# A change to a kernel

A Trainium2 kernel in raw Bass. Each change is traced through the code before it is run; then its result is given, and at the end why.

## The inputs

From the reference program:

~~~python
D_MODEL = 1024
BATCH = 1
SEQ = 256
DEPTH = 2
MEM_LEN = 256
XA_HEADS = 4
XA_HEAD_DIM = D_MODEL // XA_HEADS
D_FF = 256 * ((8 * D_MODEL // 3 + 255) // 256)
BRANCH_W = D_MODEL // 2
S5_GROUP = 16
S5_GROUPS = BRANCH_W // S5_GROUP
S5_STATE = 64
LRU_HEADS = 8
LRU_HEAD_DIM = BRANCH_W // LRU_HEADS
LRU_CONV = 4
LRU_C = 8.0
RW_HEAD_DIM = 64
RW_HEADS = BRANCH_W // RW_HEAD_DIM
RW_DECAY_RANK = 64
RW_A_RANK = 64
RW_GATE_RANK = 128
RW_COLS = 3 * BRANCH_W + RW_DECAY_RANK + RW_A_RANK + RW_GATE_RANK
N_BRANCH = 3
IN_COLS = BRANCH_W + 2 * BRANCH_W + RW_COLS + N_BRANCH * D_MODEL
IN_SPLITS = [BRANCH_W, 2 * BRANCH_W, 3 * BRANCH_W, 3 * BRANCH_W + RW_COLS]
RW_SPLITS = [BRANCH_W, 2 * BRANCH_W, 3 * BRANCH_W, 3 * BRANCH_W + RW_DECAY_RANK,
             3 * BRANCH_W + RW_DECAY_RANK + RW_A_RANK]
ALPHA = (2 * DEPTH) ** 0.25
BETA = (8 * DEPTH) ** -0.25
LN_EPS = 1e-5
RW_GN_EPS = 64e-5
kernel_name = "hybrid_s5_rglru_rwkv7_deepnorm_trunk"
~~~

The reference program's inputs, by name, type and shape:

~~~text
x: float32 [1, 256, 1024]
mem: float32 [1, 256, 1024]
ffn1_wg: float32 [2, 1024, 2816]
ffn1_wu: float32 [2, 1024, 2816]
ffn1_wd: float32 [2, 2816, 1024]
ln1_g: float32 [2, 1024]
ln1_b: float32 [2, 1024]
w_in: float32 [2, 1024, 6400]
s5_lam_re: float32 [2, 32, 64]
s5_lam_im: float32 [2, 32, 64]
s5_log_dt: float32 [2, 32]
s5_b_re: float32 [2, 32, 64, 16]
s5_b_im: float32 [2, 32, 64, 16]
s5_c_re: float32 [2, 32, 16, 64]
s5_c_im: float32 [2, 32, 16, 64]
s5_d: float32 [2, 512]
s5_glu_w1: float32 [2, 512, 1024]
s5_glu_w2: float32 [2, 512, 1024]
lru_conv_w: float32 [2, 4, 512]
lru_conv_b: float32 [2, 512]
lru_wa: float32 [2, 8, 64, 64]
lru_ba: float32 [2, 512]
lru_wx: float32 [2, 8, 64, 64]
lru_bx: float32 [2, 512]
lru_lambda: float32 [2, 512]
lru_w_out: float32 [2, 512, 1024]
rw_mu: float32 [2, 1792]
rw_w0: float32 [2, 512]
rw_w_up: float32 [2, 64, 512]
rw_a0: float32 [2, 512]
rw_a_up: float32 [2, 64, 512]
rw_g_up: float32 [2, 128, 512]
rw_k_k: float32 [2, 512]
rw_k_a: float32 [2, 512]
rw_r_k: float32 [2, 8, 64]
rw_ln_g: float32 [2, 512]
rw_ln_b: float32 [2, 512]
rw_w_out: float32 [2, 512, 1024]
mix_w_out: float32 [2, 1024, 1024]
ln2_g: float32 [2, 1024]
ln2_b: float32 [2, 1024]
xa_wq: float32 [2, 1024, 1024]
xa_wkv: float32 [2, 1024, 2048]
xa_wo: float32 [2, 1024, 1024]
ln3_g: float32 [2, 1024]
ln3_b: float32 [2, 1024]
ffn2_wg: float32 [2, 1024, 2816]
ffn2_wu: float32 [2, 1024, 2816]
ffn2_wd: float32 [2, 2816, 1024]
ln4_g: float32 [2, 1024]
ln4_b: float32 [2, 1024]
~~~

## The kernel

This version passes the check below. Parts that the changes do not touch are left out, as marked.

~~~python
from contextlib import ExitStack
import concourse.bass as bass
import numpy as np
from concourse import mybir
ALU = mybir.AluOpType
ACT = mybir.ActivationFunctionType
AX = mybir.AxisListType
F32 = mybir.dt.float32
F32R = mybir.dt.float32r
P = 128
D = 1024
T = 256
M = 256
L = 2
F = 2816
W = 512
NF = F // P
ND = D // P
NW = W // P
NT = T // P
# ... lines 21 to 24 left out
XH = 4
# ... lines 26 to 28 left out
ALPHA = (2 * L) ** 0.25
# ... lines 30 to 49 left out
    at, where = start, {}
# ... lines 51 to 57 left out
def constants():
# ... lines 59 to 76 left out
    put("cols", np.array([np.pi / 2, 1e-12, GN_EPS, -0.5, LN_EPS / ALPHA ** 2, 1.0, 0.0, 0.0], np.float32)[None, :])
    return c
def ffn_items(i):
    out = []
    for j in range(NF // 2):
# ... lines 82 to 89 stand in the diff
def plan():
    zs = [("z", j) for j in (0, 1, 6, 7, 8, 9, 10, 11, 12, 2, 3, 4, 5)]
    mid = [("gate", j) for j in range(4)] + [("w1", 0), ("w2", 0), ("w1", 1), ("w2", 1)]
# ... lines 93 to 113 stand in the diff
ROTA = [(x, b) for x in PLAN for b in range(BANKS_OF.get(x[0], 0))]
ROTA_AT = {x: n for n, x in enumerate(ROTA)}
ZORD = [x[1] for x in PLAN if x[0] == "z"]
def trunk(nc, io, consts, out):
    with ExitStack() as ctx:
# ... lines 119 to 128 left out
        per_layer, layer = {}, [0]
        def sem(name, n=None):
            s = nc.alloc_semaphore(name)
            per_layer[s.name] = n
            return s
        def at(s, n):
            return s, layer[0] * per_layer[s.name] + n
# ... lines 136 to 168 left out
        HALF_PI, TINY, GNE, NEG_HALF, LNE, ONE, ZERO = (ccol(k) for k in range(7))
        ident = const("ident")
        def pc(name, k=0, n=1):
            a = (PCOL_A if name in PCOL_A else PCOL_B)[name][0]
            return pcol[:, a + k:a + k + n]
        xtok = view(xtok_t, 0, NT, D)
        xT = [view(xTh_t, 0, ND, T), view(xTl_t, 0, ND, T)]
# ... lines 176 to 181 left out
        oT = [rounded("oT_hi", a_at, 4096, ND, T), rounded("oT_lo", w_at, 8192, ND, T)]
# ... lines 183 to 187 left out
        memT = [rounded("memT_hi", r_at, 0, ND, M), rounded("memT_lo", r_at, 2048, ND, M)]
# ... lines 189 to 199 left out
        b_bd = [view(reg_z, 1024 + 512 * i, NW, P) for i in range(2)]
        c_bd = [view(reg_z, 2048 + 512 * i, NW, P) for i in range(2)]
# ... lines 202 to 220 left out
        xf = view(work, 6144, ND, T)
# ... lines 222 to 238 left out
        stats = [small_cols(f"stats{t}", 12) for t in range(NT)]
        mv = [small_cols(f"mv{t}", 2) for t in range(NT)]
        vare = [small_cols(f"vare{t}", 1) for t in range(NT)]
        nbias = [small_cols(f"nbias{t}", 1) for t in range(NT)]
        rstd = [small_cols(f"rstd{t}", 1) for t in range(NT)]
# ... lines 244 to 252 left out
        banks = [ctx.enter_context(nc.psum_tensor(f"bank{b}", [P, 512], F32)) for b in range(8)]
        def bank(b, *dims):
            names = "abcd"[:len(dims)]
            if len(dims) <= 1:
                return banks[b][:, :]
            return banks[b][:, :].rearrange(f"p ({' '.join(names)}) -> p {' '.join(names)}",
                                            **{x: d for x, d in zip(names[1:], dims[1:])})
        def rota(kind, j, b=0):
            return ROTA_AT[((kind, j), b)] % 4
# ... lines 262 to 270 left out
        s_piece = sem("piece_multiplied", len(PIECES))
        s_hi = sem("weights_hi")
        s_lo = {"dve": sem("weights_lo_dve"), "pool": sem("weights_lo_pool")}
        s_hh = sem("hidden_hi", NF)
        s_hl = sem("hidden_lo", NF)
        s_xTp = sem("xT_lo_from_pool", 8)
# ... lines 277 to 286 left out
        s_silu = sem("silu_done", NF)
        s_h = sem("hidden_done", NF)
# ... lines 289 to 297 stand in the diff
        s_p1 = sem("prep_dve", 4)
        s_p2 = sem("prep_act", 6)
        s_p3 = sem("prep_pool", 5)
        s_bcT = sem("bc_turned", 4)
# ... lines 302 to 367 left out
        s_acc = sem("token_banks_multiplied", 12)
# ... lines 369 to 382 left out
        s_oe = sem("o_evac", 4)
        c_act, c_dve, c_pool = sem("act_chain"), sem("dve_chain"), sem("pool_chain")
        def released(item, b):
# ... lines 386 to 388 left out
            if kind in ("g1", "u1"):
                return s_h, NF // 2 + j + 1
            if kind == "rowsT":
                return s_pcol, 1
            if kind == "bcT":
# ... lines 394 to 401 stand in the diff
                return s_gact, j + 1
            if kind == "w2":
                return s_glu, 2 * j + b + 1
            if kind == "w1":
# ... lines 406 to 437 left out
        def number(kind, j, m, l=None):
            return (layer[0] if l is None else l) * len(PIECES) + INDEX[(kind, j, m)]
# ... lines 440 to 442 left out
            return raw[:, (n % RAW) * PIECE:(n % RAW + 1) * PIECE]
        def lo_flat(n):
# ... lines 445 to 453 stand in the diff
            eng.wait_ge(*at(s_piece, INDEX[(kind, j, 1)] + 1))
        class Steps:
            def __init__(self, eng, chain):
                self.eng, self.chain, self.n = eng, chain, {}
            def mark(self, ins, s):
                ins.then_inc(s, 1)
                self.n[s.name] = self.n.get(s.name, 0) + 1
                return self.n[s.name]
            def then(self, ins, s=None):
                s = s or self.chain
                self.eng.wait_ge(s, self.mark(ins, s))
        block = ctx.enter_context(nc.Block())
        @block.sync
        def _(sp):
            sp.dma_start(cst[:, 0:NCONST], consts).then_inc(s_pre, 16)
            sp.dma_start(xtok, io["x"][0].rearrange("(t p) d -> p t d", p=P)).then_inc(s_pre, 16)
# ... lines 470 to 506 left out
            def piece(l, n):
                kind, j, m = PIECES[n]
                n += l * len(PIECES)
                if n >= RAW:
                    sp.wait_ge(s_piece, n - RAW + 1)
                src, nk, cols = source(l, kind, j, m)
                sp.dma_start(slot(raw, n % RAW, nk, cols), src).then_inc(s_w[n % RAW], 16)
            for l in range(L):
                params = parameters(l)
                if l == 0:
# ... lines 517 to 519 left out
                    for n in range(RAW, len(PIECES)):
                        piece(0, n)
                        for dst, src, s in params[4 * (n - RAW):4 * (n - RAW + 1)]:
                            sp.dma_start(dst, src).then_inc(s, 16)
                else:
                    for n in range(len(PIECES)):
                        piece(l, n)
                        for dst, src, s in params[4 * n:4 * n + 4]:
                            sp.dma_start(dst, src).then_inc(s, 16)
            for t in range(NT):
                sp.wait_ge(s_last[t], 1)
                sp.dma_start(out[0, t * P:(t + 1) * P, :], xtok[:, t, :]).then_inc(s_out, 16)
            sp.wait_ge(s_out, 16 * NT)
        @block.tensor
        def _(pe):
            mm = nc.tensor.matmul
            def claim(kind, j, b=0):
                r = ROTA_AT[((kind, j), b)]
                if r >= 4:
                    pe.wait_ge(*at(*released(*ROTA[r - 4])))
                elif layer[0]:
                    s, v = released(*max((x for x in ROTA if ROTA_AT[x] % 4 == r), key=ROTA_AT.get))
                    pe.wait_ge(*at(s, v - per_layer[s.name]))
                return banks[r % 4]
            def take(kind, j, m):
                n = number(kind, j, m)
                who, i = LO_AT[n]
                pe.wait_ge(s_lo[who], i + 1)
                _, nk, cols = source(0, kind, j, m)
                return [slot(ring_hi, SPLIT_AT[n] % SPLIT, nk, cols), slot(ring_lo, n % RAW, nk, cols)]
            def mm3(o, a, b, first, last, **kw):
                mm(o, a[0], b[0], start=first, stop=False, **kw)
                mm(o, a[0], b[1], start=False, stop=False, **kw)
                return mm(o, a[1], b[0], start=False, stop=last, **kw)
            def half_chunk(kind, j, m, src, ready=None):
# ... lines 555 to 562 left out
                else:
                    if m == 0:
                        claim(kind, j)
                    o = banks[rota(kind, j)]
                    w = take(kind, j, m)
                    for i, k in enumerate(range(ND) if kind == "k" else (4, 5, 0, 1, 6, 7, 2, 3)):
                        if ready is not None and i % 2 == 0:
                            ready(k // 2)
# ... lines 571 to 597 stand in the diff
                        pe.wait_ge(*at(s_dtx, 1))
# ... lines 599 to 634 stand in the diff
                    last = nc.tensor.transpose(banks[d // 2][:, (d % 2) * T + t * P:(d % 2) * T + (t + 1) * P],
                                               xtok[:, t, d * P:(d + 1) * P], ident)
            last.then_inc(s_preT, 1)
            pe.wait_ge(s_preX, 2)
# ... lines 639 to 648 stand in the diff
                        pe.wait_ge(*at(s_z, 2))
                        pe.wait_ge(*at(s_bce, 4))
                        pe.wait_ge(*at(s_lny, 2))
# ... lines 652 to 682 left out
                def gate(j):
# ... lines 684 to 804 left out
                for c in range(NC):
# ... lines 806 to 837 left out
                    for h in range(8):
# ... lines 839 to 842 left out
                        last = mm(o, SV[:, c, h, :], G[:, 2 * q + par, C:P], start=(t == 0), stop=(c == 0),
                                  skip_group_check=True)
# ... lines 845 to 856 left out
                os = [claim("memT", 0, b) for b in range(4)]
# ... lines 858 to 863 left out
                def memory_values(j):
                    o = claim("v", j)
                    for m in range(2):
# ... lines 867 to 873 left out
                        last.then_inc(s_piece, 1)
                by_channel("k", 0, memT, lambda b: pe.wait_ge(*at(s_memTl, b + 1)))
# ... lines 876 to 883 left out
                by_channel("rw", 0, wk[0])
                by_channel("rw", 1, wk[0])
                memory_values(1)
                pe.wait_ge(*at(s_gnr, 1))
                for j in range(4):
# ... lines 889 to 896 stand in the diff
                        pe.wait_ge(*at(s_kv, 8))
                    o = claim("attn", h)
                    for t in range(NT):
                        for d in range(2):
                            last = mm(o[:, t * M:(t + 1) * M], qT[:, 2 * h + d, t * P:(t + 1) * P],
                                      kmT[:, 2 * h + d, :], start=(d == 0), stop=(d == 1))
                    last.then_inc(s_sc, 1)
                def turn_p(h):
                    pe.wait_ge(*at(s_pn, h + 1))
                    for t in range(NT):
                        for m in range(2):
                            last = nc.tensor.transpose(banks[rota("attn", h)][:, m * T + t * P:m * T + (t + 1) * P],
                                                       attn_p[:, h, t, m * P:(m + 1) * P], ident)
                    last.then_inc(s_pT, 1)
                def values(h):
                    pe.wait_ge(*at(s_pTe, h + 1))
                    for d in range(2):
                        for m in range(2):
# ... lines 915 to 921 stand in the diff
                scores(1)
                by_channel("q", 3, xT)
# ... lines 924 to 926 left out
                values(0)
# ... lines 928 to 934 stand in the diff
                project(0, 1)
                turn_p(3)
                values(2)
# ... lines 938 to 946 stand in the diff
                    ln_turn(3)
        @block.scalar
        def _(act):
            st = Steps(act, c_act)
# ... lines 951 to 978 stand in the diff
                if layer[0] or i * (NF // 2) + j >= 2:
                    act.wait_ge(*at(s_h, i * (NF // 2) + j - 1))
                st.mark(f(sil[j % 2], banks[rota(f"g{i}", j)][:, :], ACT.Silu), s_silu)
            def hidden_hi(i, j):
                hi_to(f"u{i}", j, 1, ahead=2)
                act.wait_ge(*at(s_h, i * (NF // 2) + j + 1))
                st.mark(f(hT[0][:, 2 * j:2 * j + 2, :].rearrange("p a t -> p (a t)"), htmp[j % 2], ACT.Copy), s_hh)
            def rotation(q, *piece):
                act.wait_ge(*at(s_rot, 4 * q + 1))
                sl = slice(4 * q, 4 * q + 4)
                st.mark(f(sinT[:, sl, :], rot[0], ACT.Sin, scale=float(np.pi)), s_rots)
                hi_to(*piece)
                act.wait_ge(*at(s_rot, 4 * q + 2))
                st.mark(f(cosT[:, sl, :], rot[1], ACT.Sin, scale=-float(np.pi), bias=HALF_PI), s_rots)
# ... lines 993 to 997 left out
            f(xT[0][:, 0:4, :], xf[:, 0:4, :], ACT.Copy).then_inc(s_preA, 1)
            for l in range(L):
                layer[0] = l
                def prep1():
# ... lines 1002 to 1004 left out
                    st.mark(f(u_, alam, ACT.Exp, scale=-1.0), s_p2)
                def prep2():
                    act.wait_ge(*at(s_p1, 2))
                    st.mark(f(rho, xr, ACT.Exp), s_p2)
                    st.mark(f(th, xr, ACT.Tanh, scale=0.5), s_p2)
                def prep3():
# ... lines 1011 to 1024 stand in the diff
                    for g in steps.get(j, ()):
# ... lines 1026 to 1028 left out
                rotation(3, "d0", NF // 2 - 1, 0)
                def ln_weights(n):
                    if n or layer[0]:
                        act.wait_ge(*at(s_xg, 2 * NT * n))
                    if n == 1:
                        act.wait_ge(*at(s_yrw, 1))
                    for k, x in enumerate("gb"):
# ... lines 1036 to 1044 stand in the diff
                act.wait_ge(*at(s_bce, 4))
                act.wait_ge(*at(s_rot, 16))
                for j in ZORD:
                    hi_to("z", j, ahead=1)
# ... lines 1049 to 1068 left out
                for g in range(2):
                    act.wait_ge(*at(s_lg, g + 1))
                    for t in range(NW):
                        st.mark(f(wk[2 + g][:, t, :], bank(4 + 2 * g + t // 2, 2, T)[:, t % 2, :], ACT.Sigmoid,
                                  bias=pc("bx" if g else "ba", t)), s_lga)
# ... lines 1074 to 1089 left out
                for g in range(2):
                    act.wait_ge(*at(s_lora, g + 1))
                    for t in range(NW):
                        st.mark(f(wk[1 + g][:, t, :], bank(4 + 2 * g + t // 2, 2, T)[:, t % 2, :], ACT.Sigmoid,
                                  bias=pc("a0" if g else "w0", t)), s_lora_a)
# ... lines 1095 to 1188 left out
                hi_to("v", 1)
                merged_hi(2)
# ... lines 1191 to 1204 stand in the diff
                        k = NT * h + t
                        ins = f(attn_p[:, h, t, :], banks[rota("attn", h)][:, t * M:(t + 1) * M], ACT.Exp, bias=nmax[:, k:k + 1],
                                scale=1.0 / 16.0, accum_out=rsum[:, k:k + 1])
# ... lines 1208 to 1238 left out
                hi_to("wo", 1)
                p_evac(3)
                o_hi(2)
# ... lines 1242 to 1277 stand in the diff
                    for h in range(2):
                        if t == 0 or h == 0:
                            dve.wait_ge(*at(s_acc, 3 * n + 2 * t + h + 1))
                        else:
                            done_chunk(dve, kind, j)
                        x = xtok[:, t, 512 * h:512 * h + 512]
                        ins = stt(x, banks[4 + 2 * t + h][:, :], scale, x, ALU.mult, ALU.add)
                        if h == 1:
# ... lines 1286 to 1315 stand in the diff
                dve.wait_ge(*at(s_silu, i * (NF // 2) + j + 1))
                if layer[0] or i * (NF // 2) + j >= 2:
                    dve.wait_ge(*at(s_hl, i * (NF // 2) + j - 1))
                done_chunk(dve, f"u{i}", j)
                st.mark(tt(htmp[j % 2], sil[j % 2], banks[rota(f"u{i}", j)][:, :], ALU.mult), s_h)
# ... lines 1321 to 1325 left out
            v.tensor_copy(xT[0][:, 4:8, :], xf[:, 4:8, :]).then_inc(s_preD, 1)
            dve.wait_ge(s_preD, 2)
            tt(xT[1][:, 4:8, :], xf[:, 4:8, :], xT[0][:, 4:8, :], ALU.subtract).then_inc(s_preX, 1)
# ... lines 1329 to 1386 left out
            def rotation_angle(q):
                j, sl = 2 * q + 4, slice(4 * q, 4 * q + 4)
# ... lines 1389 to 1397 left out
            def rotation_combine(q, before, within):
                sl = slice(4 * q, 4 * q + 4)
# ... lines 1400 to 1405 left out
            for l in range(L):
                layer[0] = l
                for j in range(NF // 2):
# ... lines 1409 to 1415 left out
                    if j in (5, 7, 9):
                        rotation_combine((j - 5) // 2, ("g0", j), ("u0", j, 0))
                    if j == 5:
# ... lines 1419 to 1426 stand in the diff
                    src = bank(4 + s % 2, 2, T)
                    cs = cosT[:, s:s + 1, :].to_broadcast([P, 2, T])
                    sn = sinT[:, s:s + 1, :].to_broadcast([P, 2, T])
                    tt(s5m[:, 0, :, :], src, cs, ALU.mult)
                    st.then(tt(s5m[:, 1, :, :], src, sn, ALU.mult), s_fwd)
# ... lines 1432 to 1574 left out
                dve.wait_ge(*at(s_p3, 5))
# ... lines 1576 to 1611 left out
                for c in range(NC):
# ... lines 1613 to 1616 left out
                    if c < NC - 1:
                        dve.wait_ge(*at(s_Sn, c + 1))
                        pcb = pC[:, :, c:c + 1].to_broadcast([P, NW, C])
                        src, new = bank(7, 2, NW, C)[:, 0], S0[(c + 1) % 2]
# ... lines 1621 to 1632 left out
                for b in range(4):
                    dve.wait_ge(*at(s_memTe, b + 1))
                    sl = slice(2 * b, 2 * b + 2)
# ... lines 1636 to 1649 left out
                def merged_lo(j):
                    dve.wait_ge(*at(s_mh, j + 1))
                    sl = slice(2 * j, 2 * j + 2)
# ... lines 1653 to 1661 left out
                lo_to("mix", 0, 0)
# ... lines 1663 to 1670 stand in the diff
                    st.then(v.tensor_reduce(nmax[:, k], bank(rota("attn", h), NT, M), AX.X, ALU.max))
                    st.then(ts(nmax[:, k], nmax[:, k], -1.0 / 16.0, None, ALU.mult), s_mx)
                def normalise(h):
                    dve.wait_ge(*at(s_ex2, h + 1))
                    k = slice(NT * h, NT * h + NT)
                    st.then(v.reciprocal(rinv[:, k], rsum[:, k]))
                    for t in range(NT):
                        ins = ts(attn_p[:, h, t, :], attn_p[:, h, t, :], rinv[:, NT * h + t:NT * h + t + 1], None,
                                 ALU.mult)
                    st.then(ins, s_pn)
                def o_evac(h):
                    dve.wait_ge(*at(s_o, h + 1))
                    dve.wait_ge(*at(s_oh, h + 1))
                    sl = slice(2 * h, 2 * h + 2)
# ... lines 1685 to 1698 left out
                normalise(3)
                lo_to("wo", 1, 0)
                o_evac(1)
                lo_to("wo", 1)
# ... lines 1703 to 1713 stand in the diff
            tt(xtok[:, 1, :], xtok[:, 1, :], lnbc[:, 1, :], ALU.add).then_inc(s_last[1], 1)
        @block.gpsimd
        def _(pool):
            st = Steps(pool, c_pool)
# ... lines 1718 to 1729 stand in the diff
                    st.then(tt(xtok[:, 0, :], xtok[:, 0, :], lnbc[:, 0, :], ALU.mult))
                    tt(xtok[:, 0, :], xtok[:, 0, :], lnbc[:, 1, :], ALU.add).then_inc(s_last[0], 1)
                    return
                for b in range(2):
# ... lines 1734 to 1745 stand in the diff
            def hidden_lo(i, j):
                pool.wait_ge(*at(s_hh, i * (NF // 2) + j + 1))
                hi, lo = (x[:, 2 * j:2 * j + 2, :].rearrange("p a t -> p (a t)") for x in hT)
                st.mark(tt(lo, htmp[j % 2], hi, ALU.subtract), s_hl)
# ... lines 1750 to 1755 stand in the diff
                pool.wait_ge(*at(s_par, 16 * N_PAR_DMA))
# ... lines 1757 to 1776 left out
                for i in range(2):
                    for h in range(2):
                        ins = tt(c_bd[i][:, :, 64 * h:64 * h + 64], c_raw[i],
                                 half_c[:, h:h + 1].unsqueeze(2).to_broadcast([P, NW, C]), ALU.mult)
                    st.then(ins, s_p3)
# ... lines 1782 to 1788 stand in the diff
                st.then(g.memset(lx[:, :, 0:3], 0.0), s_zz)
# ... lines 1790 to 1808 left out
                for i in range(6):
# ... lines 1810 to 1812 left out
                    for b in range(2):
                        sl = slice(8 * b, 8 * b + 8)
# ... lines 1815 to 1825 left out
                for j in range(9, 12):
# ... lines 1827 to 1836 stand in the diff
        'lru_wa', 'lru_ba', 'lru_wx', 'lru_bx', 'lru_lambda', 'lru_w_out', 'rw_mu', 'rw_w0', 'rw_w_up', 'rw_a0',
# ... lines 1838 to 1855 left out
~~~

## The check

Each version is built for the chip and then run in the instruction-level simulator with its race detector on. The run must end, and the outputs must be finite and agree with the reference within bounds. A version can fail by a data race, a semaphore race, a deadlock, NaN or inf, wrong values, a read of memory that it has not written, or a refusal by the build. The simulator fills memory that was never written with NaN and refuses most reads of bytes that still belong to an earlier tile. The race detector takes semaphore waits and drains, with what follows from them, as order. Queue order serves between TensorE's matmuls and transposes, except in the row-tile case below; on another engine it does not order a compute instruction's write after an earlier compute instruction's read, whatever the distance. It also counts as data races, when nothing orders them, two engines on one PSUM bank and 32-partition quadrant, reads included; two matmuls from different row tiles of one tiling mode into one bank and quadrant; and two Pool instructions in which different Q7 cores both read or both write the same 16 partitions, the cores being counted from each operand's start partition. A wait on an engine's compute instruction covers its earlier compute instructions. Most reads of SBUF or PSUM bytes last written under another tensor's name are refused, padding included.

## Change 1, to the kernel above

~~~diff
--- before.py
+++ after.py
@@ -82,8 +82,6 @@
         out += [(f"g{i}", j), (f"u{i}", j)]
         if i == 0 and j == 1:
             out.append(("rowsT", 0))
-        if i == 0 and j == 8:
-            out.append(("bcT", 0))
         if j >= 1:
             out.append((f"d{i}", j - 1))
     return out + [(f"d{i}", NF // 2 - 1)]
@@ -93,21 +91,22 @@
     mid += [("gate", j) for j in range(4, 8)] + [("lru", 0), ("lru", 1)] + [("gate", j) for j in range(8, 12)]
     mid += [("memT", 0)] + [("k", j) for j in range(4)] + [("v", 0), ("rw", 0), ("rw", 1), ("v", 1)]
     mid += [("mix", j) for j in range(4)] + [("v", 2), ("v", 3)]
-    out = ffn_items(0) + [("lnT", 0)] + zs + mid + [("lnT", 1)] + [("q", j) for j in range(4)] + [("attn", h) for h in range(XH)]
-    return out + [("wo", j) for j in range(4)] + [("lnT", 2)] + ffn_items(1) + [("lnT", 3)]
-BANKS_OF = {"rowsT": 1, "memT": 4, "bcT": 4, "lnT": 4, "g0": 1, "u0": 1, "g1": 1, "u1": 1, "z": 1, "gate": 1, "w1": 2, "w2": 2,
+    out = ffn_items(0) + [("bcT", 0)] + zs + mid + [("q", j) for j in range(4)] + [("attn", h) for h in range(XH)]
+    return out + [("wo", j) for j in range(4)] + ffn_items(1)
+BANKS_OF = {"rowsT": 1, "memT": 4, "bcT": 4, "g0": 1, "u0": 1, "g1": 1, "u1": 1, "z": 1, "gate": 1, "w1": 2, "w2": 2,
             "lru": 2, "rw": 2, "k": 1, "v": 1, "q": 1, "attn": 1}
-NOT_WEIGHTS = ("attn", "rowsT", "bcT", "memT", "lnT")
+NOT_WEIGHTS = ("attn", "rowsT", "bcT", "memT")
 PLAN = plan()
 FFN_KINDS = "gud"
 PIECES = [(kind, j, m) for kind, j in PLAN if kind not in NOT_WEIGHTS for m in range(2)]
 INDEX = {x: n for n, x in enumerate(PIECES)}
 PLAIN = ("w1", "w2", "lru", "rw")
+POOL_LO = [("gate", j, m) for j in range(12) for m in range(2)] + [("g0", 0, 0), ("g1", 0, 0), ("z", 0, 0)]
 SPLIT_AT = {}
 LO_AT = {}
 for _n, _x in enumerate(PIECES * L):
     if _x[0] not in PLAIN:
-        _who = "pool" if _x[0] == "gate" else "dve"
+        _who = "pool" if _x in POOL_LO else "dve"
         SPLIT_AT[_n] = len(SPLIT_AT)
         LO_AT[_n] = (_who, sum(w == _who for w, _ in LO_AT.values()))
 SPLITS = list(SPLIT_AT)
@@ -289,9 +288,12 @@
         s_lny = sem("ln_residual_read", 8)
         s_lnv = sem("ln_variance", 8)
         s_lnr = sem("ln_rstd", 8)
+        s_lnb = sem("ln_bias", 8)
+        s_xha = sem("xT_hi_from_act", 8)
+        s_xhd = sem("xT_hi_from_dve", 8)
         s_lnx = sem("ln_normalised_dve", 4)
         s_lnxa = sem("ln_normalised_act", 8)
-        s_lnT = sem("ln_turned", 8)
+        s_lnT = sem("ln_turned", 20)
         s_xTa = sem("xT_from_act", 8)
         s_xTd = sem("xT_from_dve", 8)
         s_xg = sem("x_tok_gain_applied", 16)
@@ -394,8 +396,6 @@
                 return (s_bce, b + 1)
             if kind == "memT":
                 return s_memTl, b + 1
-            if kind == "lnT":
-                return (s_xTa, 2 * j + b + 1) if b < 2 else (s_xTd, 2 * j + b - 1)
             if kind == "z":
                 return s_z, ZORD.index(j) + 1
             if kind == "gate":
@@ -445,9 +445,9 @@
             return ring_lo[:, (n % RAW) * PIECE:(n % RAW + 1) * PIECE]
         def hi_flat(f):
             return ring_hi[:, (f % SPLIT) * PIECE:(f % SPLIT + 1) * PIECE]
-        def split_index(kind, j, m=1, ahead=0, l=None):
+        def split_index(kind, j, m=1, ahead=0, l=None, further=True):
             i = min(SPLIT_AT[number(kind, j, m, l)] + ahead, len(SPLITS) - 1)
-            if i + 1 < len(SPLITS) and SPLITS[i + 1] == SPLITS[i] + 1:
+            if further and i + 1 < len(SPLITS) and SPLITS[i + 1] == SPLITS[i] + 1:
                 i += 1
             return i
         def done_chunk(eng, kind, j):
@@ -571,27 +571,63 @@
                         last = mm3(o[:, m * T:(m + 1) * T], [x[:, k, :] for x in w], [x[:, k, :] for x in src],
                                    i == 0, i == ND - 1)
                 last.then_inc(s_piece, 1)
+            def first_chunk(kind, j, n):
+                o, order = claim(kind, j), (4, 5, 6, 7, 0, 1, 2, 3)
+                ws = []
+                for m in range(2):
+                    ws.append(take(kind, j, m))
+                    for i, k in enumerate(order):
+                        if m == 0 and i % 2 == 0:
+                            if k < 4:
+                                pe.wait_ge(*at(s_xha, 2 * n + k // 2 + 1))
+                            else:
+                                pe.wait_ge(*at(s_xhd, 2 * n + k // 2 - 1))
+                        for w in ws[m]:
+                            mm(o[:, m * T:(m + 1) * T], w[:, k, :], xT[0][:, k, :], start=(m == 0 and i == 0 and w is ws[0][0]),
+                               stop=False, skip_group_check=True)
+                for m in range(2):
+                    for i, k in enumerate(order):
+                        if m == 0 and i % 2 == 0:
+                            if k < 4:
+                                pe.wait_ge(*at(s_xTp, 2 * n + k // 2 + 1))
+                            else:
+                                pe.wait_ge(*at(s_xTd, 2 * n + k // 2 - 1))
+                        last = mm(o[:, m * T:(m + 1) * T], ws[m][0][:, k, :], xT[1][:, k, :], start=False,
+                                  stop=(i == ND - 1), skip_group_check=True)
+                    last.then_inc(s_piece, 1)
             def by_channel(kind, j, src, ready=None):
                 half_chunk(kind, j, 0, src, ready)
                 half_chunk(kind, j, 1, src)
-            def token_piece(kind, j, m, src, first, last_chunk):
+            def token_piece(kind, j, m, src, first):
                 w = take(kind, j, m)
-                end = last_chunk and m == 1
                 for t in range(NT):
                     for h in range(2):
                         last = mm3(banks[4 + 2 * t + h][:, :], [x[:, 2 * j + m, t * P:(t + 1) * P] for x in src],
-                                   [x[:, 0, 512 * h:512 * (h + 1)] for x in w], first and m == 0, end)
-                        if end and (t == 0 or h == 0):
-                            last.then_inc(s_acc, 1)
+                                   [x[:, 0, 512 * h:512 * (h + 1)] for x in w], first and m == 0, False)
                 last.then_inc(s_piece, 1)
             def by_token(kind, j, src, first, last_chunk):
+                if last_chunk:
+                    return token_last(kind, j, src)
                 for m in range(2):
-                    token_piece(kind, j, m, src, first, last_chunk)
+                    token_piece(kind, j, m, src, first)
+            def token_last(kind, j, src):
+                ws = [take(kind, j, m) for m in range(2)]
+                for t in range(NT):
+                    for h in range(2):
+                        for m, w in enumerate(ws):
+                            last = mm3(banks[4 + 2 * t + h][:, :], [x[:, 2 * j + m, t * P:(t + 1) * P] for x in src],
+                                       [x[:, 0, 512 * h:512 * (h + 1)] for x in w], False, m == 1)
+                            if t == 1 and h == 1:
+                                last.then_inc(s_piece, 1)
+                            elif m == 1:
+                                last.then_inc(s_acc, 1)
             def ffn(i):
                 for kind, j in ffn_items(i):
                     if kind[0] in "gu":
-                        by_channel(kind, j, xT, xT_ready(2) if (kind, j) == ("g1", 0) else
-                                   xT_ready(-1) if (kind, j) == ("g0", 0) and layer[0] else None)
+                        if kind[0] == "g" and j == 0 and (i or layer[0]):
+                            first_chunk(kind, j, 2 if i else -1)
+                        else:
+                            by_channel(kind, j, xT)
                     elif kind == "rowsT":
                         o = claim("rowsT", 0)
                         pe.wait_ge(*at(s_par, 16 * N_PAR_DMA))
@@ -599,36 +635,35 @@
                         nc.tensor.transpose(o[:, 0:NA], prow[0:NA, 0, :], ident[0:NA, 0:NA])
                         nc.tensor.transpose(o[:, P:P + NB - P], prow[0:NB - P, 1, :], ident[0:NB - P, 0:NB - P])\
                             .then_inc(s_rowsT, 1)
-                    elif kind == "bcT":
-                        pe.wait_ge(*at(s_p3, 4))
-                        for b, src in enumerate(b_bd + c_bd):
-                            o = claim("bcT", 0, b)
-                            for t in range(NW):
-                                last = nc.tensor.transpose(o[:, t * P:(t + 1) * P], src[:, t, :], ident)
-                            last.then_inc(s_bcT, 1)
                     else:
                         if j == 0 and (i or layer[0]):
                             pe.wait_ge(*at(s_lny, 3 * NT * i))
                         pe.wait_ge(*at(s_hl, i * (NF // 2) + j + 1))
                         by_token(kind, j, hT, j == 0, j == NF // 2 - 1)
-            def ln_turn(n):
-                os = [claim("lnT", n, b) for b in range(4)]
-                for t in range(NT):
-                    pe.wait_ge(*at(s_lnxa, NT * n + t + 1))
-                    if t == 1:
-                        pe.wait_ge(*at(s_lnx, n + 1))
-                    for d in range(ND):
-                        last = nc.tensor.transpose(os[d // 2][:, (d % 2) * T + t * P:(d % 2) * T + (t + 1) * P],
-                                                   xtok[:, t, d * P:(d + 1) * P], ident)
-                    last.then_inc(s_lnT, 1)
-            def xT_ready(n):
-                def wait(b):
-                    if b < 2:
-                        pe.wait_ge(*at(s_xTa, 2 * n + b + 1))
-                        pe.wait_ge(*at(s_xTp, 2 * n + b + 1))
-                    else:
-                        pe.wait_ge(*at(s_xTd, 2 * n + b - 1))
-                return wait
+            def ln_turn(n, between=None):
+                def turn(t, d):
+                    return nc.tensor.transpose(banks[4 + d // 2][:, (d % 2) * T + t * P:(d % 2) * T + (t + 1) * P],
+                                               xtok[:, t, d * P:(d + 1) * P], ident)
+                pe.wait_ge(*at(s_lny, NT * n + NT))
+                pe.wait_ge(*at(s_lnxa, NT * n + 1))
+                for d in range(ND):
+                    last = turn(0, d)
+                last.then_inc(s_lnT, 1)
+                if between:
+                    between()
+                pe.wait_ge(*at(s_lnx, n + 1))
+                for b in (2, 3, 0, 1):
+                    if b == 0:
+                        pe.wait_ge(*at(s_lnxa, NT * n + 2))
+                    turn(1, 2 * b)
+                    turn(1, 2 * b + 1).then_inc(s_lnT, 1)
+            def turn_bc(bs):
+                for b in bs:
+                    o, src = claim("bcT", 0, b), (b_bd + c_bd)[b]
+                    pe.wait_ge(*at(s_p3, b + 1))
+                    for t in range(NW):
+                        last = nc.tensor.transpose(o[:, t * P:(t + 1) * P], src[:, t, :], ident)
+                    last.then_inc(s_bcT, 1)
             pe.wait_ge(s_pre, 32)
             for t in range(NT):
                 for d in range(ND):
@@ -639,10 +674,14 @@
             for l in range(L):
                 layer[0] = l
                 ffn(0)
-                ln_turn(0)
+                turn_bc((0, 1))
+                ln_turn(0, lambda: turn_bc((2, 3)))
                 zq = list(ZORD)
                 def z_chunk():
-                    by_channel("z", zq.pop(0), xT, xT_ready(0) if len(zq) == len(ZORD) - 1 else None)
+                    if len(zq) == len(ZORD):
+                        first_chunk("z", zq.pop(0), 0)
+                    else:
+                        by_channel("z", zq.pop(0), xT)
                 def s5_in(s):
                     t, q = s // 4, s % 4
                     if s == 0:
@@ -889,8 +928,8 @@
                     pe.wait_ge(*at(s_ml, j + 1))
                     by_token("mix", j, merged_r, j == 0, j == 3)
                 memory_values(2)
+                ln_turn(1)
                 memory_values(3)
-                ln_turn(1)
                 def scores(h):
                     pe.wait_ge(*at(s_q, h + 1))
                     if h == 0:
@@ -915,7 +954,7 @@
                             last = mm(banks[rota("attn", h)][:, d * T:(d + 1) * T], vm[:, m, (2 * h + d) * P:(2 * h + d + 1) * P],
                                       attn_pT[:, h, m, :], start=(m == 0), stop=(m == 1))
                     last.then_inc(s_o, 1)
-                by_channel("q", 0, xT, xT_ready(1))
+                first_chunk("q", 0, 1)
                 by_channel("q", 1, xT)
                 scores(0)
                 by_channel("q", 2, xT)
@@ -928,7 +967,7 @@
                 scores(3)
                 def project(j, m):
                     pe.wait_ge(*at(s_oe, j + 1))
-                    token_piece("wo", j, m, oT, j == 0, j == 3)
+                    token_piece("wo", j, m, oT, j == 0)
                 project(0, 0)
                 turn_p(2)
                 values(1)
@@ -938,9 +977,10 @@
                 project(1, 0)
                 values(3)
                 project(1, 1)
-                for j in (2, 3):
-                    project(j, 0)
-                    project(j, 1)
+                project(2, 0)
+                project(2, 1)
+                pe.wait_ge(*at(s_oe, 4))
+                token_last("wo", 3, oT)
                 ln_turn(2)
                 ffn(1)
                 if l + 1 < L:
@@ -951,28 +991,29 @@
             def f(o, i, func, **kw):
                 return nc.scalar.activation(o, i, func, **kw)
             hi_at = [0]
-            def hi_to(kind, j, m=1, ahead=0, l=None):
-                while hi_at[0] <= split_index(kind, j, m, ahead, l):
+            def hi_to(kind, j, m=1, ahead=0, l=None, further=True):
+                while hi_at[0] <= split_index(kind, j, m, ahead, l, further):
                     i = hi_at[0]
                     if i >= SPLIT:
                         act.wait_ge(s_piece, SPLITS[i - SPLIT] + 1)
                     loaded(act, SPLITS[i])
                     st.mark(f(hi_flat(i), raw_flat(SPLITS[i]), ACT.Copy), s_hi)
                     hi_at[0] += 1
-            def normalise(n):
-                for t in range(NT):
-                    act.wait_ge(*at(s_lnr, NT * n + t + 1))
-                    x = xtok[:, t, 512 * t:]
-                    st.mark(f(x, x, ACT.Identity, scale=rstd[t], bias=nbias[t]), s_lnxa)
+            def normalise(n, t):
+                act.wait_ge(*at(s_lnb, NT * n + t + 1))
+                x = xtok[:, t, 0:D if t == 0 else 512]
+                st.mark(f(x, x, ACT.Identity, scale=rstd[t], bias=nbias[t]), s_lnxa)
             def ln(n):
-                act.wait_ge(*at(s_lnT, NT * n + NT))
+                def affine(o, b):
+                    for d in (2 * b, 2 * b + 1):
+                        ins = f(o[:, d, :], bank(4 + b, 2, T)[:, d % 2, :], ACT.Identity, scale=pc(f"ln{n}_g", d),
+                                bias=pc(f"ln{n}_b", d))
+                    return ins
                 for b in range(2):
-                    src = bank(rota("lnT", n, b), 2, T)
-                    for m in range(2):
-                        d = 2 * b + m
-                        ins = f(xf[:, d, :], src[:, m, :], ACT.Identity, scale=pc(f"ln{n}_g", d), bias=pc(f"ln{n}_b", d))
-                    st.then(ins)
-                    st.mark(f(xT[0][:, 2 * b:2 * b + 2, :], xf[:, 2 * b:2 * b + 2, :], ACT.Copy), s_xTa)
+                    act.wait_ge(*at(s_lnT, 5 * n + 4 + b))
+                    st.mark(affine(xT[0], b), s_xha)
+                for b in range(2):
+                    st.mark(affine(xf, b), s_xTa)
             def silu(i, j):
                 hi_to(f"u{i}", j, 0)
                 done_chunk(act, f"g{i}", j)
@@ -1011,14 +1052,14 @@
                     act.wait_ge(*at(s_p1, 3))
                     st.mark(f(s1, ang, ACT.Sin, scale=0.5), s_p2)
                     st.mark(f(c1, aab, ACT.Sin, scale=-0.5, bias=HALF_PI), s_p2)
-                def prep_evac():
-                    for b in range(4):
+                def prep_evac(bs):
+                    for b in bs:
                         dst = view(bT if b < 2 else cT, 512 * (b % 2), 512)
                         act.wait_ge(*at(s_bcT, b + 1))
                         ins = f(dst, banks[rota("bcT", 0, b)][:, :], ACT.Copy, scale=-1.0 if b == 3 else 1.0)
                         st.mark(ins, s_bce)
                 steps = {2: [prep1], 4: [prep2, prep3], 5: [lambda: rotation(0, "u0", 5, 0)],
-                         7: [lambda: rotation(1, "u0", 7, 0)], 9: [prep_evac, lambda: rotation(2, "u0", 9, 0)]}
+                         7: [lambda: rotation(1, "u0", 7, 0)], 9: [lambda: rotation(2, "u0", 9, 0)]}
                 for j in range(NF // 2):
                     if j in steps:
                         hi_to("g0", j)
@@ -1036,9 +1077,13 @@
                         act.dma_start(lnbc[:, k, :], io[f"ln{n + 1}_{x}"][l].unsqueeze(0).to_broadcast([P, D]))\
                             .then_inc(s_lnw, 16)
                 ln_weights(0)
-                hi_to("z", ZORD[0])
-                normalise(0)
+                hi_to("z", ZORD[0], 0, further=False)
+                normalise(0, 0)
+                prep_evac((0, 1))
+                hi_to("z", ZORD[0], further=False)
+                normalise(0, 1)
                 ln(0)
+                prep_evac((2, 3))
                 dst = {0: zu[:, 0:2, :], 1: zu[:, 2:4, :], 2: lx[:, 0:2, 3:], 3: lx[:, 2:4, 3:],
                        4: ly[:, 0:2, :], 5: ly[:, 2:4, :]}
                 dst.update({6 + k: zrw[:, 2 * k:2 * k + 2, 1:] for k in range(7)})
@@ -1191,14 +1236,17 @@
                 merged_hi(3)
                 hi_to("mix", 0)
                 v_evac(1)
-                hi_to("v", 2, ahead=1)
+                hi_to("v", 2, 0, further=False)
+                normalise(1, 0)
+                hi_to("v", 2, 1, further=False)
+                normalise(1, 1)
+                hi_to("v", 3, 0, further=False)
                 v_evac(2)
-                hi_to("v", 3)
-                normalise(1)
+                hi_to("v", 3, 1, further=False)
+                ln(1)
                 hi_to("q", 0, 0)
                 v_evac(3)
                 hi_to("q", 0)
-                ln(1)
                 def softmax_exp(h):
                     act.wait_ge(*at(s_mx, h + 1))
                     for t in range(NT):
@@ -1242,36 +1290,39 @@
                 hi_to("wo", 2, 0)
                 o_hi(3)
                 ln_weights(2)
-                hi_to("g1", 0)
-                normalise(2)
+                hi_to("g1", 0, 0, further=False)
+                normalise(2, 0)
+                hi_to("g1", 0, 1, further=False)
+                normalise(2, 1)
                 ln(2)
                 for j in range(NF // 2):
                     silu(1, j)
                     hidden_hi(1, j)
                 ln_weights(3)
-                hi_to("d1", NF // 2 - 1)
+                hi_to("d1", NF // 2 - 1, further=False)
                 if l + 1 < L:
-                    hi_to("g0", 0, l=l + 1)
-                    normalise(3)
+                    hi_to("g0", 0, 0, l=l + 1, further=False)
+                    normalise(3, 0)
+                    hi_to("g0", 0, 1, l=l + 1, further=False)
+                    normalise(3, 1)
                     ln(3)
                 else:
-                    act.wait_ge(*at(s_lnr, NT * 3 + 1))
-                    st.mark(f(xtok[:, 0, :], xtok[:, 0, :], ACT.Identity, scale=rstd[0], bias=nbias[0]), s_lnxa)
+                    normalise(3, 0)
         @block.vector
         def _(dve):
             st = Steps(dve, c_dve)
             v = nc.vector
             tt, ts, stt = v.tensor_tensor, v.tensor_scalar, v.scalar_tensor_tensor
             lo_at = [0]
-            def lo_to(kind, j, m=1, ahead=0, l=None):
-                while lo_at[0] <= split_index(kind, j, m, ahead, l):
+            def lo_to(kind, j, m=1, ahead=0, l=None, further=True):
+                while lo_at[0] <= split_index(kind, j, m, ahead, l, further):
                     i = lo_at[0]
                     if LO_AT[SPLITS[i]][0] == "dve":
                         dve.wait_ge(s_hi, i + 1)
                         n = SPLITS[i]
                         st.mark(tt(lo_flat(n), raw_flat(n), hi_flat(i), ALU.subtract), s_lo["dve"])
                     lo_at[0] += 1
-            def ln(n, kind, j, scale, after, within=()):
+            def ln(n, kind, j, scale, after, within=(), between=()):
                 if n or layer[0]:
                     dve.wait_ge(*at(s_xg, 2 * NT * n))
                 for t in range(NT):
@@ -1286,30 +1337,32 @@
                             st.then(ins, s_lny)
                         else:
                             st.then(ins)
-                    if within and t == 1:
-                        lo_to(*within[1])
-                    for h in range(2):
-                        st.then(v.bn_stats(stats[t][:, 6 * h:6 * h + 6], xtok[:, t, 512 * h:512 * h + 512]))
+                        st.then(v.bn_stats(stats[t][:, 6 * h:6 * h + 6], x))
                     st.then(v.bn_aggr(mv[t], stats[t]))
                     st.mark(ts(vare[t], mv[t][:, 1:2], LNE, None, ALU.add), s_lnv)
-                    if within:
-                        lo_to(*within[2 * t])
+                for piece in within:
+                    lo_to(*piece, further=False)
                 dve.wait_ge(*at(s_lnr, NT * n + NT))
                 if n == 3 and layer[0] == L - 1:
                     st.then(ts(xtok[:, 1, :], xtok[:, 1, :], mv[1][:, 0:1], rstd[1], ALU.subtract, ALU.mult))
                     return
-                x = xtok[:, 1, 0:512]
+                x = xtok[:, 1, 512:D]
                 st.mark(ts(x, x, mv[1][:, 0:1], rstd[1], ALU.subtract, ALU.mult), s_lnx)
+                def affine(o, b):
+                    for d in (2 * b, 2 * b + 1):
+                        ins = ts(o[:, d, :], bank(4 + b, 2, T)[:, d % 2, :], pc(f"ln{n}_g", d), pc(f"ln{n}_b", d),
+                                 ALU.mult, ALU.add)
+                    return ins
+                for piece in between:
+                    lo_to(*piece, further=False)
+                for b in range(2, 4):
+                    dve.wait_ge(*at(s_lnT, 5 * n + b))
+                    st.mark(affine(xT[0], b), s_xhd)
                 for piece in after:
-                    lo_to(*piece)
-                dve.wait_ge(*at(s_lnT, NT * n + NT))
+                    lo_to(*piece, further=False)
                 for b in range(2, 4):
-                    src, sl = bank(rota("lnT", n, b), 2, T), slice(2 * b, 2 * b + 2)
-                    for m in range(2):
-                        d = 2 * b + m
-                        ins = ts(xf[:, d, :], src[:, m, :], pc(f"ln{n}_g", d), pc(f"ln{n}_b", d), ALU.mult, ALU.add)
-                    st.then(ins)
-                    st.then(v.tensor_copy(xT[0][:, sl, :], xf[:, sl, :]))
+                    sl = slice(2 * b, 2 * b + 2)
+                    st.then(affine(xf, b))
                     st.mark(tt(xT[1][:, sl, :], xf[:, sl, :], xT[0][:, sl, :], ALU.subtract), s_xTd)
             def hidden(i, j):
                 lo_to(f"u{i}", j, 1, 1)
@@ -1419,8 +1472,7 @@
                         prep_b()
                     hidden(0, j)
                 rotation_combine(3, ("d0", NF // 2 - 2), ("d0", NF // 2 - 1, 0))
-                lo_to("d0", NF // 2 - 1)
-                lo_to("z", ZORD[0], 0)
+                lo_to("d0", NF // 2 - 1, further=False)
                 ln(0, "d0", NF // 2 - 1, 0.5 / ALPHA, [("z", ZORD[0])])
                 def s5_forward(s):
                     dve.wait_ge(*at(s_bu, s + 1))
@@ -1663,8 +1715,9 @@
                 merged_lo(2)
                 lo_to("mix", 0)
                 merged_lo(3)
-                lo_to("v", 2, 0)
-                ln(1, "mix", 3, 1.0 / ALPHA, [("q", 0)], [("v", 2), ("v", 3, 0), ("v", 3)])
+                lo_to("v", 2, 0, further=False)
+                ln(1, "mix", 3, 1.0 / ALPHA, [("v", 3)], [("v", 2)], [("v", 3, 0)])
+                lo_to("q", 0)
                 def score_max(h):
                     dve.wait_ge(*at(s_sc, h + 1))
                     k = slice(NT * h, NT * h + NT)
@@ -1703,11 +1756,11 @@
                 o_evac(2)
                 lo_to("wo", 2, 0)
                 o_evac(3)
-                lo_to("g1", 0, 0)
+                lo_to("wo", 3, further=False)
                 ln(2, "wo", 3, 1.0 / ALPHA, [("g1", 0)])
                 for j in range(NF // 2):
                     hidden(1, j)
-                lo_to("d1", NF // 2 - 1)
+                lo_to("d1", NF // 2 - 1, further=False)
                 ln(3, "d1", NF // 2 - 1, 0.5 / ALPHA, [("g0", 0, 1, 0, l + 1)] if l + 1 < L else [])
             dve.wait_ge(*at(s_lnw, 32 * 4))
             st.then(tt(xtok[:, 1, :], xtok[:, 1, :], lnbc[:, 0, :], ALU.mult))
@@ -1718,12 +1771,14 @@
             g = nc.gpsimd
             tt = g.tensor_tensor
             g.memset(wgate[:, :], 0.0).then_inc(s_zero, 1)
-            def ln(n):
+            def ln(n, first=None):
                 final = n == 3 and layer[0] == L - 1
+                if first:
+                    piece_lo(*first)
                 for t in range(NT):
                     pool.wait_ge(*at(s_lnv, NT * n + t + 1))
-                    st.then(tt(rstd[t], vare[t], NEG_HALF, ALU.pow))
-                    st.then(g.tensor_scalar(nbias[t], mv[t][:, 0:1], rstd[t], -1.0, ALU.mult, ALU.mult), s_lnr)
+                    st.then(tt(rstd[t], vare[t], NEG_HALF, ALU.pow), s_lnr)
+                    st.mark(g.tensor_scalar(nbias[t], mv[t][:, 0:1], rstd[t], -1.0, ALU.mult, ALU.mult), s_lnb)
                 pool.wait_ge(*at(s_lnw, 32 * (n + 1)))
                 if final:
                     pool.wait_ge(*at(s_lnxa, NT * n + 1))
@@ -1734,12 +1789,15 @@
                     pool.wait_ge(*at(s_xTa, 2 * n + b + 1))
                     sl = slice(2 * b, 2 * b + 2)
                     st.mark(tt(xT[1][:, sl, :], xf[:, sl, :], xT[0][:, sl, :], ALU.subtract), s_xTp)
+                pool.wait_ge(*at(s_xTd, 2 * n + 2))
+                pool.wait_ge(*at(s_lnT, 5 * n + 5))
                 for t in range(NT):
-                    pool.wait_ge(*at(s_lnT, NT * n + t + 1))
                     st.then(tt(xtok[:, t, :], xtok[:, t, :], lnbc[:, 0, :], ALU.mult), s_xg)
                     st.then(tt(xtok[:, t, :], xtok[:, t, :], lnbc[:, 1, :], ALU.add), s_xg)
             def gate_lo(j, m):
-                n = number("gate", j, m)
+                piece_lo("gate", j, m)
+            def piece_lo(kind, j, m, l=None):
+                n = number(kind, j, m, l)
                 i = SPLIT_AT[n]
                 pool.wait_ge(s_hi, i + 1)
                 st.then(tt(lo_flat(n), raw_flat(n), hi_flat(i), ALU.subtract), s_lo["pool"])
@@ -1750,6 +1808,7 @@
             pool.wait_ge(s_preA, 2)
             tt(xT[1][:, 0:4, :], xf[:, 0:4, :], xT[0][:, 0:4, :], ALU.subtract).then_inc(s_preX, 1)
             pool.wait_ge(s_preX, 2)
+            piece_lo("g0", 0, 0, 0)
             for l in range(L):
                 layer[0] = l
                 pool.wait_ge(s_zero, 1)
@@ -1782,7 +1841,7 @@
                     hidden_lo(0, 7 + i)
                 for j in range(9, NF // 2):
                     hidden_lo(0, j)
-                ln(0)
+                ln(0, ("z", ZORD[0], 0))
                 pool.wait_ge(*at(s_bce, 4))
                 pool.wait_ge(*at(s_rot, 16))
                 st.then(g.memset(zrw[:, :, 0:1], 0.0), s_zz)
@@ -1827,10 +1886,10 @@
                     gate_lo(j, 0)
                     gate_lo(j, 1)
                 ln(1)
-                ln(2)
+                ln(2, ("g1", 0, 0))
                 for j in range(NF // 2):
                     hidden_lo(1, j)
-                ln(3)
+                ln(3, ("g0", 0, 0, l + 1) if l + 1 < L else None)
 N_PAR_DMA = len(ROWS_A) + len(ROWS_B)
 _INS = ['x', 'mem', 'ffn1_wg', 'ffn1_wu', 'ffn1_wd', 'ln1_g', 'ln1_b', 'w_in', 's5_lam_re', 's5_lam_im', 's5_log_dt',
         's5_b_re', 's5_b_im', 's5_c_re', 's5_c_im', 's5_d', 's5_glu_w1', 's5_glu_w2', 'lru_conv_w', 'lru_conv_b',
~~~

### Trace

1. The hunks in order.
- Plan: `bcT` moves after `ffn_items(0)`; `lnT` leaves the rotation of banks 0-3; `POOL_LO` gives `g0/g1/z (0,0)` to Pool.
- Semaphores: `s_lnb`, `s_xha`, `s_xhd` added; `s_lnT` is now 20 per layer; `split_index` gets `further`.
- PE: `first_chunk`, `token_last`, `ln_turn` on banks 4-7, `turn_bc`; `ln_turn(1)` moves before `memory_values(3)`; `wo` 3 goes through `token_last`.
- ACT: `normalise(n, t)`, `ln` writing `xT[0]` from PSUM, `prep_evac` in two halves, new `hi_to` order.
- DVE: `ln` with new statistics order, `within`/`between`/`after`, and `s_xhd`.
- Pool: `s_lnr` marks rstd, `s_lnb` marks nbias; new waits before the gain; `piece_lo`.

2. Rotation. Each removed `lnT` held 4 entries, and `bcT` moves its 4, so every item keeps its bank modulo 4. `bcT` entries now follow g9, u9, g10, u10, which all finish. The first four z chunks wait `s_bce` 1 to 4; `prep_evac((0, 1))` and `((2, 3))` give these without needing a z chunk.

3. Pool's lo order. `LO_AT` numbers by piece order: g0(0,0), z(0,0), 24 gates, g1(0,0), then layer 1. Pool issues `piece_lo("g0", 0, 0, 0)`, `ln(0, ("z", ZORD[0], 0))`, the gates, `ln(2, ("g1", 0, 0))`, `ln(3, ("g0", 0, 0, l + 1))`. `ZORD[0]` is 0. The orders agree, and DVE's `lo_to` skips entries that are not its own.

4. `s_lnT`. PE increments at 5n+1 (t=0, all banks), 5n+2 (bank 6), 5n+3 (bank 7), 5n+4 (bank 4), 5n+5 (bank 5). DVE waits `5 * n + b` for b=2,3: banks 6,7. ACT waits `5 * n + 4 + b`: banks 4,5. At n=3 the values are 16 to 20, matching 20 per layer. PE never writes a bank that a reader has been let into.

5. Does PE overwrite accumulators unread? `pe.wait_ge(*at(s_lny, NT * n + NT))` needs the h==1 residual read of both t, so banks 4-7 are all read. For xtok, `s_lnxa` 2n+1 covers t=0 whole; `s_lnx` covers t=1 columns 512 to 1023, which d=4..7 read; `s_lnxa` 2n+2 precedes d=0..3. ACT's slice for t=1 is 0:512 and DVE's is 512:D: disjoint and complete.

6. Are banks 4-7 reused too early afterwards? ACT's second affine reads banks 4,5 before `s_xTa`; Pool waits it before `s_xTp`, and `first_chunk` waits `s_xTp` 2n+1 and 2n+2. DVE's reads of 6,7 precede `s_xTd`, also waited. So `s5_in`, `wo`, and the next `d` write after every read. The old `s_lny` wait alone would not cover this; `first_chunk` does.

7. `first_chunk` accumulation. Only m=0, i=0, hi weight has start. The Trainium skill's PSUM page says start clears written bits over the bank in the written quadrants and that a matmul without it overwrites where the bit is clear. Columns T..2T are thus overwritten first at m=1, then added to. Products are hi·hi, lo·hi, hi·lo, as in `mm3`. The claim of the bank precedes all.

8. Counts for `s_xha`/`s_xhd`: k=0,2 wait 2n+1, 2n+2; k=4,6 wait 2n+1, 2n+2. With n=-1 in layer 1, `at` gives 8-2+1=7 and 8, layer 0's `ln(3)`. `s_xTd` for DVE is the same.

9. `token_last`. For (t,h) = (0,0),(0,1),(1,0), m=1 increments `s_acc`: 3n+1..3n+3. At (1,1) each m increments `s_piece`, after its weights' last use. DVE reads banks 4,5,6 by `s_acc` and 7 by `done_chunk`. Start is False, and j=0 opened each bank. `pe.wait_ge(*at(s_oe, 4))` replaces the wait lost with `project(3, m)`.

10. Overwriting xT. ACT and DVE write `xT[0]` after `s_lnT` values that follow PE's earlier chunk reads. Previous Pool and DVE readers were awaited by PE in the earlier `first_chunk` or by `s_preX`. DVE's `tt(xT[1]...)` follows `st.then(affine(xf, b))`, whose wait covers the earlier unwaited `xT[0]` writes. Pool's subtraction waits `s_xTa`, later on ACT than `s_xha`.

11. Small columns. DVE reads rstd[1] after `s_lnr` 2n+2; ACT reads rstd and nbias after `s_lnb`. Can DVE rewrite `mv` while Pool still forms nbias? DVE's next `ln` waits `s_xg`, later on Pool. Can Pool rewrite rstd under ACT? Pool waited `s_xTa` and `s_xTd` before the gain. The gain waits `s_lnT` 5n+5, so PE's xtok reads are over.

12. Deadlock at `ln(1)`. PE: mix 3, v2, turn, v3. ACT: hi v2,0 (taking the mix pieces too), normalise 0, hi v2,1, normalise 1, hi v3,0, `v_evac(2)`, hi v3,1, `ln(1)`. DVE: lo v2,0, residuals, lo v2,1, x, lo v3,0, affine, lo v3,1. PE's v2 needs hi/lo v2,1: ACT's hi follows normalise(1, 0), which needs only mix 3, Pool and DVE's first half. Hi v3,1 needs no more than pieces through v2,1 freed if the rings hold at least 2. `RAW` and `SPLIT` are not shown, but no cycle appears for any size from 2.

13. Deadlock at `ln(0)`. PE's `turn_bc((0, 1))` needs `s_p3`, released before Pool's last `hidden_lo`, which PE has already awaited. ACT's `prep_evac((0, 1))` sits between normalises and needs only those turns; `(2, 3)` are turned in `between`, after `s_lnxa` 2n+1. Hi z(0,0) comes before normalise(0, 0), so Pool's first `piece_lo` is served; hi z(0,1) serves DVE's `after`. No cycle.

14. `ln(2)` and `ln(3)`. ACT makes hi through g1(0,0), including wo 3, before normalise(2, 0), and DVE's `lo_to("wo", 3, further=False)` supplies `token_last`. `("g0", 0, 1, 0, l + 1)` binds m=1, ahead=0, l. The final case calls `normalise(3, 0)` with slice 0:D, as before.

15. Later `bcT` sources. `b_bd`/`c_bd` lie in `reg_z`. Does a z evacuation or the `zrw` memset overwrite them first? Both ACT and Pool wait `s_bce` 4, which follows all turns. Other users of `reg_z` during j=9,10 lie in lines left out.

16. Operands. ACT and DVE read PSUM and write SBUF with per-partition scalars; `xT[0]` already took outputs of both engines. Pool touches SBUF only.

17. Weighing: no printed line yields a race, hang or wrong sum. The riskiest access is the second affine read of banks 4-7 against the next PE writer, closed by `first_chunk`'s `s_xTp` and `s_xTd` waits. Remaining risk is in omitted aliases and ring sizes. The forecast is a pass.

Verdict before the run: it passes the check (chance of passing: 83 in 100).

### Result

The version passed the check. It also gave the right result on a Trainium2 chip.

## Why change 1 passed

A near version deadlocked:

~~~text
DeadlockException: Deadlock detected!
simulate(): machine quiescent with 12 timeline(s) still parked — deadlock:
  Core 0: PE waits for DVE, DVE waits for PE.
  Core 0: PE is stuck at I-5723 (EventSemaphore, just before kernel.py:551): weights_lo_dve (Sem115) is 128 and must be >= 129. DVE I-16848 (TensorTensor, kernel.py:1323) would add 1, but comes 19 instructions after I-16814, where DVE is stuck; 261 more instructions would add to it.
[cut]
~~~

From that version to this one:

~~~diff
--- before.py
+++ after.py
@@ -584,5 +584,5 @@
                                 pe.wait_ge(*at(s_xhd, 2 * n + k // 2 - 1))
                         for w in ws[m]:
-                            mm(o[:, m * T:(m + 1) * T], w[:, k, :], xT[0][:, k, :], start=(i == 0 and w is ws[m][0]),
+                            mm(o[:, m * T:(m + 1) * T], w[:, k, :], xT[0][:, k, :], start=(m == 0 and i == 0 and w is ws[0][0]),
                                stop=False, skip_group_check=True)
                 for m in range(2):
@@ -1757,4 +1757,5 @@
                 lo_to("wo", 2, 0)
                 o_evac(3)
+                lo_to("wo", 3, further=False)
                 ln(2, "wo", 3, 1.0 / ALPHA, [("g1", 0)])
                 for j in range(NF // 2):
~~~

The easiest break was the last `wo` chunk before `ln(2)`. `token_last("wo", 3, oT)` takes both halves, `ws = [take(kind, j, m) for m in range(2)]`, before it adds to `s_acc`. DVE's `ln(2, ...)` waits on `s_acc` before it reaches any split (its earlier wait, on `s_xg`, is for Pool), and its `within` is empty. So both lo halves must be queued earlier, and `lo_to("wo", 3, further=False)` does that. The preceding `lo_to("wo", 2, 0)` reaches only `("wo", 2, 1)`.

The near version lacks that call. DVE splits per layer up to `("wo", 2, 1)`: 66 - 1 for the first feed-forward, 26 - 1 for z, 8 each for k, v, mix and q, 6 for wo, or 128. The message has `weights_lo_dve` at 128 with 129 needed: `("wo", 3, 0)`. The total over two layers is 2 × (128 + 2 + 65) = 390, leaving 262, the message's 1 plus 261 more. PE is already past its wait for `s_oe` 4, so `o_evac(3)` is done and DVE is stuck inside `ln(2)`. The next `lo_to` call there is the `after` piece loop, which starts the split only once the residuals are read. The other line that differs, the `start` in `first_chunk`, changes no wait and has no part in the deadlock. By the rule in step 7, a second start at m=1 would clear the written bits of the m=0 columns, and their later products would overwrite instead of add.

The deciding rule comes from the code and is confirmed by the message: DVE issues in order, so a split queued behind a wait on PE cannot feed PE's work before that wait.

The trace in hindsight. The forecast was right. Step 14 decided it: `lo_to("wo", 3, further=False)` supplies `token_last`. It gave this one clause without running the case where the call is absent; step 17 ranked the reuse of banks 4-7 higher, a risk the run also clears. Step 12's "no cycle appears for any size from 2" is a guess, since `RAW` and `SPLIT` are left out; the pass settles only the sizes used. Steps 13 and 15 lean partly on left-out Pool and `reg_z` lines, which the simulator pass settles for this build. The chip result was reported separately as right.

To carry over. When a chunk is changed to take both weight halves before its first result, check that the engine splitting those weights queues both splits ahead of its own wait on that result.
